# A change to a kernel

A Trainium2 kernel in Tile. Each change is traced through the code before it is run; then its result is given, and at the end why.

## The inputs

From the reference program:

~~~python
D_MODEL = 1024
BATCH = 1
SEQ = 1024
DEPTH = 1
CHUNK = 64
N_MIXERS = 2
SB_HEADS = 16
SB_HEAD_DIM = D_MODEL // SB_HEADS
Q_BLOCK = 128
LRU_WIDTH = D_MODEL
LRU_BLOCKS = 16
LRU_BLOCK_W = LRU_WIDTH // LRU_BLOCKS
LRU_C = 8.0
CONV_W = 4
D_FF = 2816
NORM_EPS = 1e-6
kernel_name = "macaron_stickbreak_rglru_hybrid"
_drawn_inputs = setup_inputs
def setup_inputs(seed: int = 0) -> dict:
    key = jax.random.key(seed)
    keys = iter(jax.random.split(key, 40))
    def normal(shape, scale):
        return jax.random.normal(next(keys), shape, jnp.float32) * scale
    def gain(n):
        return 1.0 + normal((n,), 0.02)
    def lam_init(n):
        a_c = jax.random.uniform(next(keys), (n,), jnp.float32, 0.9, 0.999)
        a = a_c ** (1.0 / LRU_C)
        return jnp.log(a) - jnp.log1p(-a)
    d, f, w = D_MODEL, D_FF, LRU_WIDTH
    p = {}
    p["x"] = normal((BATCH, SEQ, d), 1.0)
    p["l0_ff1_norm"] = gain(d)
    p["l0_ff1_w_in"] = normal((d, 2 * f), d ** -0.5)
    p["l0_ff1_w_out"] = normal((f, d), f ** -0.5)
    p["l0_mix_norm"] = gain(d)
    p["l0_sb_w_qkv"] = normal((d, 3 * SB_HEADS * SB_HEAD_DIM), d ** -0.5)
    p["l0_sb_q_norm"] = gain(SB_HEAD_DIM)
    p["l0_sb_k_norm"] = gain(SB_HEAD_DIM)
    p["l0_sb_w_o"] = normal((SB_HEADS * SB_HEAD_DIM, d), d ** -0.5)
    p["l0_ff2_norm"] = gain(d)
    p["l0_ff2_w_in"] = normal((d, 2 * f), d ** -0.5)
    p["l0_ff2_w_out"] = normal((f, d), f ** -0.5)
    p["l1_ff1_norm"] = gain(d)
    p["l1_ff1_w_in"] = normal((d, 2 * f), d ** -0.5)
    p["l1_ff1_w_out"] = normal((f, d), f ** -0.5)
    p["l1_mix_norm"] = gain(d)
    p["l1_lru_w_in"] = normal((d, 2 * w), d ** -0.5)
    p["l1_lru_conv_w"] = normal((CONV_W, w), CONV_W ** -0.5)
    p["l1_lru_conv_b"] = normal((w,), 0.01)
    p["l1_lru_w_r"] = normal((LRU_BLOCKS, LRU_BLOCK_W, LRU_BLOCK_W), LRU_BLOCK_W ** -0.5)
    p["l1_lru_b_r"] = normal((w,), 0.01)
    p["l1_lru_w_i"] = normal((LRU_BLOCKS, LRU_BLOCK_W, LRU_BLOCK_W), LRU_BLOCK_W ** -0.5)
    p["l1_lru_b_i"] = normal((w,), 0.01)
    p["l1_lru_lambda"] = lam_init(w)
    p["l1_lru_w_o"] = normal((w, d), w ** -0.5)
    p["l1_ff2_norm"] = gain(d)
    p["l1_ff2_w_in"] = normal((d, 2 * f), d ** -0.5)
    p["l1_ff2_w_out"] = normal((f, d), f ** -0.5)
    return p
def setup_inputs(seed=0):
    import zlib
    import numpy as np
    out = dict(_drawn_inputs(seed))
    spreads = {}
    factors = {'l0_ff1_norm': 5.878,
     'l0_mix_norm': 4.449,
     'l0_sb_q_norm': 8.0,
     'l0_sb_k_norm': 8.0,
     'l0_ff2_norm': 8.0}
    for name, (base, spread) in spreads.items():
        noise = np.random.default_rng([zlib.crc32(name.encode()), seed]).standard_normal(out[name].shape)
        drawn = base * np.exp(spread * noise) if base else spread * noise
        out[name] = __import__('jax').numpy.asarray(drawn.astype(out[name].dtype))
    for name, factor in factors.items():
        out[name] = (out[name] * factor).astype(out[name].dtype)
    return out
~~~

## The kernel

This version passes the check below.

~~~python
from contextlib import ExitStack, contextmanager
from functools import partial
import concourse.bass as bass
import concourse.tile as tile
from concourse import mybir
from concourse._compat import with_exitstack
from concourse.masks import make_identity
F32 = mybir.dt.float32
F32R = mybir.dt.float32r
I32 = mybir.dt.int32
AF = mybir.ActivationFunctionType
ALU = mybir.AluOpType
AX = mybir.AxisListType
PSUM = bass.MemoryType.PSUM
P = 128
T = 1024
D = 1024
F = 2816
H = 16
DH = 64
NT = T // P
KD = D // P
NJ = F // P
NP = H // 2
EPS = 1e-6
NHALF = 512
ORDER = (4, 5, 6, 7, 0, 1, 2, 3)
BANKS = {"bz": 3, "bq": 2, "bt": 2, "bo": 1, "ka": 2, "kc": 2, "kb": 4, "ma": 4, "mb": 4}
ON_POOL = {
    "k1", "last w5", "last w7", "w0", "w4", "w5", "wo0", "wo1", "wo2", "wo3", "wql0", "wql2", "wql3", "xl0",
    "xl2", "xl3", "xl4",
}
FILLS = ({2: 1, 1: 1, 0: 1, 8: 1}, {4: 1, 2: 2, 1: 1})
PLAN = (
    ("prep", 0, 1), ("use", 0, 1), ("prep", 1, 1), ("prep", 0, 0), ("prep", 1, 0), ("use", 0, 0),
    ("use", 1, 1), ("use", 1, 0),
)
PLAN_LAST = PLAN
RAW = 6
RH = 4
U_TILES = 18
PLACES = (0, 1, 2, 3, 9, 10, 11, 12, 4, 13, 14, 15, 5, 6, 7, 8)
IN_TURN = ("ka", "kc", "kb", "ma", "mb")
CHUNK = 256
NQ = NJ // 2
CHUNKS = ((0, 1), (2, 3), (4, 5), (6, 7), (8, 9), (10,))
SEVEN = (
    (5, "ma", True, (((0, 0), -1), ((0, 1), 1))),
    (1, "mb", True, (((0, 0), 1), ((1, 1), 1))),
    (4, "ma", True, (((1, 0), 1),)),
    (3, "mb", True, (((0, 1), 1), ((1, 1), 1))),
    (7, "ma", False, (((0, 0), 1),)),
    (2, "mb", True, (((1, 0), 1), ((1, 1), -1))),
    (6, "ma", True, (((1, 1), 1),)),
)
EARLY_CHUNKS = 3
BY_BLOCK = 3
SOON = 40
ON_POOL_H = {2: (1,), 6: (1, 3, 5)}
W_OF = {
    1: ((0, 0), (1, 1), "add"), 2: ((0, 0),), 3: ((0, 1), (1, 1), "subtract"), 4: ((1, 0), (0, 0), "subtract"),
    5: ((1, 1),), 6: ((0, 0), (0, 1), "add"), 7: ((1, 0), (1, 1), "add"),
}
H_OF = {
    1: ((0, 0), (1, 1), "add"), 2: ((0, 1), (1, 1), "add"), 3: ((0, 0),), 4: ((1, 1),), 5: ((0, 0), (1, 0), "add"),
    6: ((0, 1), (0, 0), "subtract"), 7: ((1, 0), (1, 1), "subtract"),
}
OFF = {"w": 0, "v": 20, "p": 60, "e": 0, "g": 5}
LAG = 1
SHARE = 7
EARLY = ("bq",)
ROUND = ("bq", "bt", "bq", "bt", "bo")
@with_exitstack
def macaron_kernel(ctx, tc, x, g1, w1_in, w1_out, gm, w_qkv, gq, gk, w_o, g2, w2_in, w2_out, out):
    nc = tc.nc
    act, dve, pool_e, pe, sp = nc.scalar, nc.vector, nc.gpsimd, nc.tensor, nc.sync
    cpool = ctx.enter_context(tc.tile_pool(name="cpool", bufs=1))
    dram = ctx.enter_context(tc.tile_pool(name="dram", bufs=1, space=bass.MemoryType.DRAM))
    turn = [0]
    place = {"u": 0, "rp": 0, "raw": 0, "rh": 0}
    def lane(name):
        return pool_e if name in ON_POOL else dve
    @contextmanager
    def pools(*names, side=None):
        with ExitStack() as s:
            yield {n: s.enter_context(tc.tile_pool(name=n, bufs=2, side=side, reuse_waits="tile")) for n in names}
    psum = []
    @contextmanager
    def banks(name):
        with tc.tile_pool(name=name, bufs=1, space=PSUM, reuse_waits="tile") as p:
            psum.append((p, {}))
            yield
            psum.pop()
    @contextmanager
    def sooner(n):
        n = min(n, tc.cur_priority)
        tc.cur_priority -= n
        yield
        tc.cur_priority += n
    def bank(tag):
        p, used = psum[-1]
        if tag not in IN_TURN:
            return p.tile([P, NHALF], F32, name=tag, bufs=BANKS[tag])
        i = used[tag] = (used.get(tag, -1) + 1) % BANKS[tag]
        return p.tile([P, NHALF], F32, name=f"{tag}{i}", bufs=1)
    def any_bank(tags=ROUND):
        turn[0] += 1
        return bank(tags[turn[0] % len(tags)])
    ident = cpool.tile([P, P], F32, name="ident")
    make_identity(nc, ident)
    below = cpool.tile([P, 16], F32, name="below")
    xh = cpool.tile([P, KD, T], F32R, name="xh")
    xl = cpool.tile([P, KD, T], F32R, name="xl")
    above = cpool.tile([P, 112], F32, name="above")
    pool_e.memset(below, 0.0)
    pool_e.memset(above, 0.0)
    x_keep = [dram.tile([T, D], F32, name=f"x_keep{i}") for i in range(2)]
    o_keep = dram.tile([NP * P, T], F32, name="o_keep")
    def split(raw, hi, lo, engine=None):
        act.activation(hi, raw, AF.Copy)
        (engine or dve).tensor_tensor(lo, raw, hi.bitcast(F32), op=ALU.subtract)
    def rsqrt(pool, ss, inv_n):
        shape = list(ss.shape)
        a = pool.tile(shape, F32, name="rs_a")
        ha = pool.tile(shape, F32, name="rs_ha")
        u = pool.tile(shape, F32, name="rs_u")
        y = pool.tile(shape, F32, name="rs_y")
        dve.tensor_scalar(a, ss, inv_n, EPS, op0=ALU.mult, op1=ALU.add)
        dve.tensor_scalar(y.bitcast(I32), a.bitcast(I32), -0.5, -550020641.0, op0=ALU.mult, op1=ALU.add)
        dve.tensor_scalar(ha, a, 0.5, None, op0=ALU.mult)
        for _ in range(3):
            dve.tensor_tensor(u, y, ha, op=ALU.mult)
            dve.tensor_tensor(u, u, y, op=ALU.mult)
            dve.scalar_tensor_tensor(out=y, in0=u, scalar=1.5, in1=y, op0=ALU.subtract, op1=ALU.mult)
        return y
    def load_gain(pl, g):
        t = pl["xs"].tile([P, D], F32, name="gain", bufs=1)
        sp.dma_start(t, g.broadcast_to([P, D]))
        return t
    HALVES = [slice(c * NHALF, (c + 1) * NHALF) for c in range(2)]
    def rows(tb):
        return slice(tb * P, (tb + 1) * P)
    def squares(pl, row, tbs, ss, halves=(0, 1)):
        for i, tb in enumerate(tbs):
            for h in halves:
                junk = pl["hs"].tile([P, NHALF], F32, name="hs", bufs=1)
                act.activation(junk, row(tb, h), AF.Square, accum_out=ss[:, i, h : h + 1])
    def norm(pl, row, tbs, gain, ss=None):
        n = len(tbs)
        if ss is None:
            ss = pl["xs"].tile([P, n, 2], F32, name="ss")
            squares(pl, row, tbs, ss)
        st = pl["xs"].tile([P, n], F32, name="st")
        dve.tensor_tensor(st, ss[:, :, 0], ss[:, :, 1], op=ALU.add)
        r = rsqrt(pl["xs"], st, 1.0 / D)
        turns = []
        for i, tb in enumerate(tbs):
            xs = pl["xs"].tile([P, D], F32, name="xs")
            for h in range(2):
                dve.scalar_tensor_tensor(
                    out=xs[:, HALVES[h]], in0=row(tb, h), scalar=r[:, i : i + 1], in1=gain[:, HALVES[h]],
                    op0=ALU.mult, op1=ALU.mult,
                )
            turns.append(partial(turned, xs, tb))
        return turns
    def turned(xs, tb, bk, tl=None):
        for d in range(2):
            tp = bank(bk)
            for k in range(4):
                pe.transpose(tp[:, k * P : (k + 1) * P], xs[:, (4 * d + k) * P : (4 * d + k + 1) * P], ident)
            dst = (slice(None), slice(4 * d, 4 * d + 4), slice(tb * P, (tb + 1) * P))
            tp = tp.rearrange("p (k c) -> p k c", c=P)
            split(tp, xh[dst], xl[dst])
            if tl is None:
                continue
            q = (slice(None), slice(None), slice(tb % 4 * P, (tb % 4 + 1) * P))
            t1, t2, t3, t4 = (t[q] for t in tl)
            if tb >= 4:
                act.activation(t4 if d else t1, tp, AF.Copy)
            elif d == 0:
                act.activation(t3, tp, AF.Copy)
                dve.tensor_tensor(t1, tp, t1, op=ALU.subtract)
            else:
                dve.tensor_tensor(t3, tp, t3, op=ALU.subtract)
                dve.tensor_tensor(t2, tp, t1, op=ALU.subtract)
                pool_e.tensor_tensor(t4, t4, t2, op=ALU.subtract)
    def mm3(dst, pairs, start=True, stop=True, onto=False):
        n = len(pairs)
        for i, ((ah, al), (bh, bl)) in enumerate(pairs):
            pe.matmul(dst, ah, bh, start=start and i == 0, stop=False, skip_group_check=onto)
            pe.matmul(dst, ah, bl, start=False, stop=False, skip_group_check=onto)
            pe.matmul(dst, al, bh, start=False, stop=stop and i == n - 1, skip_group_check=onto)
    def mixed(pl):
        return [pl[f"tl{i}"].tile([P, 4, NHALF], F32, name=f"tl{i}", bufs=1) for i in range(4)]
    def in_turn(pl, name, n, shape, dt):
        i = place[name] % n
        place[name] += 1
        return pl[f"{name}{i}"].tile(shape, dt, name=name, bufs=1)
    def raw_tile(pl):
        return in_turn(pl, "raw", RAW, [P, D], F32)
    def stream(pl, w_in, q, part):
        c0 = part * F + q * 2 * P
        halves = []
        for d in range(2):
            raw = raw_tile(pl).rearrange("p (k c) -> p k c", k=4)
            sp.dma_start(
                raw, w_in[d * NHALF : (d + 1) * NHALF, c0 : c0 + 2 * P].rearrange("(k p) c -> p k c", p=P)
            )
            halves.append(raw)
        return halves
    def columns(raw, j):
        return raw[:, :, j * P : (j + 1) * P]
    def operand_raw(pl, w_out, keep, m, c):
        qs = CHUNKS[c]
        n = len(qs)
        w_q = w_out.rearrange("(q j p) c -> p q j c", j=2, p=P)
        parts = []
        for j, h in W_OF[m][:2]:
            parts.append(raw_tile(pl).rearrange("p (q c) -> p q c", q=2)[:, :n])
            sp.dma_start(parts[-1], w_q[:, qs[0] : qs[0] + n, j, HALVES[h]])
        h = in_turn(pl, "rh", RH, [P, D], F32) if "rh0" in pl else raw_tile(pl)
        parts.append(h.rearrange("p (q c) -> p q c", q=2)[:, :n])
        sp.dma_start(parts[-1], keep[m][c])
        return parts
    def u_tile(pl):
        return in_turn(pl, "u", U_TILES, [P, 4, P], F32R)
    def small(pl, name):
        return pl[name].tile([P, NHALF], F32, name=name, bufs={"s": 5, "sf": 4, "g": 5, "h": 8}[name])
    def unit(pl, src, engine):
        hi, lo = u_tile(pl), u_tile(pl)
        split(src, hi, lo, engine)
        return hi, lo
    T0, T1 = HALVES[1], HALVES[0]
    def first_pair(pl, raws, turns):
        place["u"] = 0
        us = {
            (j, part): [unit(pl, columns(raws[part][d], j), pool_e) for d in range(2)]
            for j in range(2)
            for part in range(2)
        }
        turns = list(turns)
        hb = {}
        for t, c in ((0, T0), (1, T1)):
            ps = {key: bank("ka" if key[1] == 0 else "kc") for key in us}
            for c0 in range(0, NHALF, CHUNK):
                cc = slice(c.start + c0, c.start + c0 + CHUNK)
                for key, w in us.items():
                    if key == (1, 1) and turns:
                        turns.pop(0)()
                    mm3(
                        ps[key][:, c0 : c0 + CHUNK],
                        [
                            ((w[k // 4][0][:, k % 4], w[k // 4][1][:, k % 4]), (xh[:, k, cc], xl[:, k, cc]))
                            for k in range(KD)
                        ],
                    )
            for j in range(2):
                g, h = small(pl, "h"), small(pl, "h")
                act.activation(g, ps[j, 0], AF.Silu)
                dve.tensor_tensor(h, ps[j, 1], g, op=ALU.mult)
                hb[j, t] = h
        return hb
    def ffn_in(pl, w_in, keep, tl, hb, right, last):
        def put(q, hb):
            c = next(i for i, qs in enumerate(CHUNKS) if q in qs)
            for m in (3, 4, 1, 2, 6, 5, 7):
                of = H_OF[m]
                src = hb[of[0]]
                if len(of) == 3:
                    src = small(pl, "h")
                    dve.tensor_tensor(src, hb[of[0]], hb[of[1]], op=getattr(ALU, of[2]))
                sp.dma_start(keep[m][c][:, q - CHUNKS[c][0], :], src)
        parts = []
        for i in (0, 1, 3):
            hi, lo = (pl[f"t{i}{n}"].tile([P, 4, NHALF], F32R, name=f"t{i}{n}", bufs=1) for n in "hl")
            for k in (slice(0, 2), slice(2, 4)):
                split(tl[i][:, k], hi[:, k], lo[:, k])
            parts.append([(hi[:, k], lo[:, k]) for k in range(4)])
        split(tl[2], xh[:, 0:4, T1], xl[:, 0:4, T1])
        right.close()
        def quarter(d, c):
            return [(xh[:, 4 * d + k, c], xl[:, 4 * d + k, c]) for k in range(4)]
        b11, b21, b22 = quarter(0, T0), quarter(1, T0), quarter(1, T1)
        t1, t2, t4 = parts
        t3 = quarter(0, T1)
        def prepare(raw):
            a11, a12, a21, a22 = (columns(raw[d], j) for j in range(2) for d in range(2))
            f = {}
            us = {}
            def mix(n, x, y, op):
                f[n] = small(pl, "sf").rearrange("p (k c) -> p k c", c=P)
                dve.tensor_tensor(f[n], x, y, op=op)
            us["a11"] = unit(pl, a11, pool_e)
            mix("s1", a21, a22, ALU.add)
            us["s1"] = unit(pl, f["s1"], pool_e)
            mix("s2", f["s1"], a11, ALU.subtract)
            us["a12"] = unit(pl, a12, pool_e)
            us["s2"] = unit(pl, f["s2"], pool_e)
            mix("s4", a12, f["s2"], ALU.subtract)
            us["s4"] = unit(pl, f["s4"], pool_e)
            mix("s3", a11, a21, ALU.subtract)
            us["s3"] = unit(pl, f["s3"], pool_e)
            us["a22"] = unit(pl, a22, pool_e)
            return us
        def product(b, w, xs, fresh):
            mm3(b, [((w[0][:, k], w[1][:, k]), xs[k]) for k in range(4)], start=fresh, onto=not fresh)
        def seven(us, result):
            def copy(b):
                s = small(pl, "s")
                act.activation(s, b, AF.Copy)
                return s
            def out(j, t, b, s):
                dve.tensor_tensor(result(j, t), b, s, op=ALU.add)
            a, c = bank("ka"), bank("kc")
            product(a, us["a11"], b11, True)
            s1 = copy(a)
            product(c, us["s1"], t1, True)
            s5 = copy(c)
            b = bank("kb")
            product(b, us["a12"], b21, True)
            out(0, 0, b, s1)
            product(a, us["s2"], t2, False)
            s2 = copy(a)
            product(c, us["s4"], b22, False)
            out(0, 1, c, s2)
            product(a, us["s3"], t3, False)
            s3 = copy(a)
            out(1, 1, a, s5)
            b = bank("kb")
            product(b, us["a22"], t4, True)
            out(1, 0, b, s3)
        more = ExitStack()
        pl = pl | more.enter_context(pools("sf", "s", "g", side="right"))
        before = hb
        for q in range(1, NQ):
            gs, hb = {}, {}
            def gate(j, t):
                gs[j, t] = small(pl, "g")
                return gs[j, t]
            def up(j, t):
                hb[j, t] = small(pl, "h")
                return hb[j, t]
            with sooner(SOON if q == 1 else 0):
                us = prepare(stream(pl, w_in, q, 0))
            seven(us, gate)
            if q == 1:
                put(0, before)
            for g in gs.values():
                act.activation(g, g, AF.Silu)
            us = prepare(stream(pl, w_in, q, 1))
            if q == NQ - 1:
                last()
            seven(us, up)
            for k, h in hb.items():
                pool_e.tensor_tensor(h, h, gs[k], op=ALU.mult)
            put(q, hb)
        more.close()
    def ffn_out(pl, w_out, keep, x_from, ahead, at):
        place["rp"] = 0
        x_sb = [pl[f"x{h}"].tile([P, NT, NHALF], F32, name=f"x{h}", bufs=1) for h in range(2)]
        def room(n):
            i = PLACES[place["rp"] % len(PLACES)]
            place["rp"] += 1
            return pl[f"rp{i}"].tile([P, 2, NHALF], F32R, name="rp", bufs=1)[:, :n]
        def operands(m, c):
            n = len(CHUNKS[c])
            *w, h = ahead.pop((m, c), None) or operand_raw(pl, w_out, keep, m, c)
            if len(w) == 2:
                dve.tensor_tensor(w[0], w[0], w[1], op=getattr(ALU, W_OF[m][2]))
            wh, wl, hh, hl = (room(n) for _ in range(4))
            split(w[0], wh, wl, pool_e)
            split(h, hh, hl, pool_e if c in ON_POOL_H.get(m, ()) else dve)
            return (wh, wl), (hh, hl)
        def load(th, h):
            for tb in range(4 * (1 - th), 4 * (1 - th) + 4):
                sp.dma_start(x_sb[h][:, tb, :], x_from[rows(tb), HALVES[h]])
        open_banks = {}
        loaded = set()
        for m, tag, fresh, goes in SEVEN:
            last = m == SEVEN[-1][0]
            if fresh:
                open_banks[tag] = [bank(tag) for _ in range(4)]
            bs = open_banks[tag]
            ops = [operands(m, c) for c in range(len(CHUNKS))]
            for (th, h), _ in goes:
                if (th, h) not in loaded:
                    load(th, h)
                    loaded.add((th, h))
            def add(ts, cs):
                for c in cs:
                    (wh, wl), (hh, hl) = ops[c]
                    for i, q in enumerate(CHUNKS[c]):
                        for t in ts:
                            s = slice(t * P, (t + 1) * P)
                            mm3(
                                bs[t], [((hh[:, i, s], hl[:, i, s]), (wh[:, i], wl[:, i]))],
                                fresh and q == 0, q == NQ - 1, not fresh,
                            )
            n = len(CHUNKS) - BY_BLOCK if last else len(CHUNKS)
            for c in range(n):
                add(range(4), [c])
                at(x_sb, m, c)
            for t in range(4):
                add([t], range(n, len(CHUNKS)))
                for (th, h), sign in goes:
                    xc = x_sb[h][:, 4 * (1 - th) + t, :]
                    dve.scalar_tensor_tensor(
                        out=xc, in0=bs[t], scalar=0.5 * sign, in1=xc, op0=ALU.mult, op1=ALU.add
                    )
                if last:
                    at(x_sb, m, f"block {t}")
            at(x_sb, m, "end")
    def keeps(name):
        return {
            m: [dram.tile([P, len(qs), NHALF], F32, name=f"{name}_{m}_{c}") for c, qs in enumerate(CHUNKS)]
            for m in range(1, 8)
        }
    STREAM = (*(f"u{i}" for i in range(U_TILES)), "h")
    SECOND = (*(f"rh{i}" for i in range(RH)), *(f"rp{i}" for i in range(len(PLACES))), "x0", "x1")
    RAWS = [f"raw{i}" for i in range(RAW)]
    MIXED = [f"tl{i}" for i in (0, 1, 3, 2)]
    SPLIT = [f"t{i}{n}" for i in (0, 1, 3) for n in "hl"]
    def early(pl, w_out, keep, ahead):
        for c in range(EARLY_CHUNKS):
            m = SEVEN[0][0]
            ahead[m, c] = operand_raw(pl, w_out, keep, m, c)
    keep = keeps("k1")
    pending = []
    with pools(*RAWS) as pr:
        ops = {}
        right = ExitStack()
        tl = mixed(right.enter_context(pools(*MIXED, side="right")))
        with banks("ps1"), pools(*STREAM) as pa:
            with pools("x") as px, pools("xs", "hs", side="right") as pl:
                rows_of = {}
                def load_x(tbs):
                    for tb in tbs:
                        rows_of[tb] = px["x"].tile([P, D], F32, name="x", bufs=NT)
                        sp.dma_start(rows_of[tb], x[rows(tb), :])
                def normed(tbs):
                    pending.extend(norm(pl, lambda tb, h: rows_of[tb][:, HALVES[h]], tbs, gain))
                def turn_rows(tbs):
                    while pending:
                        pending.pop(0)("kb", tl)
                    if tbs:
                        normed(tbs)
                load_x(ORDER[:2])
                gain = load_gain(pl, g1)
                ahead = [stream(pr, w1_in, 0, 0)]
                load_x(ORDER[2:4])
                ahead.append(stream(pr, w1_in, 0, 1))
                load_x(ORDER[4:])
                normed(ORDER[:2])
                turn_rows(ORDER[2:4])
                hb = first_pair(
                    pa | pr, ahead, [lambda i=i: turn_rows(ORDER[i : i + 2]) for i in (4, 6, 8)]
                )
            with pools(*SPLIT) as pt:
                ffn_in(pa | pr | pt, w1_in, keep, tl, hb, right, lambda: early(pr, w1_out, keep, ops))
        norms = ExitStack()
        pn = norms.enter_context(pools("xs", "hs", side="right"))
        with banks("ps2"), pools(*SECOND) as pl:
            gain_m = load_gain(pn, gm)
            half = pn["xs"].tile([P, 4, 2], F32, name="half", bufs=1)
            def at(x_sb, m, where):
                def row(tb, h):
                    return x_sb[h][:, tb, :]
                def store(tbs, hs):
                    for tb in tbs:
                        for h in hs:
                            sp.dma_start(x_keep[0][rows(tb), HALVES[h]], row(tb, h))
                def turn_rows(bk, n):
                    for _ in range(n):
                        pending.pop(0)(bk)
                if (m, where) == (7, "end"):
                    pending.extend(norm(pn, row, (4, 5), gain_m))
                    store((4, 5, 6, 7), (0, 1))
                elif (m, where) == (2, 3):
                    turn_rows("ma", 2)
                elif (m, where) == (2, "end"):
                    squares(pn, row, range(4), half, (0,))
                    pending.extend(norm(pn, row, (6, 7), gain_m))
                    store(range(4), (0,))
                elif (m, where) == (6, 2):
                    turn_rows("mb", 2)
                elif m == 6 and str(where).startswith("block"):
                    t = int(where[-1])
                    if len(pending) == 2:
                        turn_rows("mb", 1)
                    squares(pn, row, (t,), half[:, t : t + 1], (1,))
                    pending.extend(norm(pn, row, (t,), gain_m, half[:, t : t + 1]))
                    store((t,), (1,))
            ffn_out(pl | pr, w1_out, keep, x, ops, at)
    on_banks = ExitStack()
    on_banks.enter_context(banks("psa"))
    with pools(
        "raw_qkv", "wq1", "wq0", "wq2", "qk1", "qk0", "vst0", "sq", "vst1", "st1", "st0", "om", "w", "first", "th", "o"
    ) as pl:
        first = pl["first"].tile([P, T], F32, name="first", bufs=1)
        pool_e.memset(first, 0.0)
        dve.tensor_copy(first[:, :P], ident)
        g_sb = []
        for nm, src in (("gq", gq), ("gk", gk)):
            t = cpool.tile([P, 1], F32, name=nm + "_sb")
            sp.dma_start(t, src)
            g_sb.append(t)
        def qkv_weights(p):
            wh, wl = {}, {}
            for k0 in (4, 0) if p == 0 else (0, 4):
                wq = pl[f"wq{(2 * p + k0 // 4) % 3}"]
                h_ = wq.tile([P, 4, 3 * P], F32R, name="wqh", bufs=1)
                l_ = wq.tile([P, 4, 3 * P], F32R, name="wql", bufs=1)
                for k in range(k0, k0 + 4, 2):
                    raw = pl["raw_qkv"].tile([P, 2, 3, P], F32, name="raw_qkv")
                    src = w_qkv[k * P : (k + 2) * P, :].rearrange("(k p) (a c) -> p k a c", p=P, a=3)
                    for i in range(2):
                        sp.dma_start(raw[:, i], src[:, i, :, p * P : (p + 1) * P])
                    ks = slice(k - k0, k - k0 + 2)
                    raw = raw.rearrange("p k a c -> p k (a c)")
                    split(raw, h_[:, ks], l_[:, ks], lane(f"wql{k // 2}") if p else pool_e)
                for k in range(4):
                    wh[k0 + k], wl[k0 + k] = h_[:, k, :], l_[:, k, :]
            return wh, wl
        def qkv(p, state):
            wh, wl = qkv_weights(p)
            vst = state["v"] = pl[f"vst{p % 2}"].tile([P, NT, 4, DH], F32R, name="vst", bufs=1)
            for half in (1, 0):
                b4 = range(half * 4, half * 4 + 4)
                qk = pl[f"qk{half}"].tile([P, 4, 6, DH], F32, name=f"qk{half}", bufs=1)
                state["qk", half] = qk
                ssq = pl["sq"].tile([P, 4, 4], F32, name="ssq")
                for i, tb in enumerate(b4):
                    ps = bank("bq" if p else "bz")[:, : 3 * P]
                    t = rows(tb)
                    mm3(ps, [((xh[:, k, t], xl[:, k, t]), (wh[k], wl[k])) for k in range(KD)])
                    with sooner(OFF["e"]):
                        sq = pl["sq"].tile([P, 4, DH], F32, name="sq")
                        act.activation(qk[:, i, 0:2].rearrange("p a b -> p (a b)"), ps[:, :P], AF.Copy)
                        pk = ps[:, P : 2 * P].rearrange("p (a b) -> p a b", b=DH)
                        pk = pk.unsqueeze(2).to_broadcast([P, 2, 2, DH])
                        act.activation(qk[:, i, 2:6].rearrange("p (a c) b -> p a c b", c=2), pk, AF.Copy)
                        act.activation(sq.rearrange("p a b -> p (a b)"), ps[:, : 2 * P], AF.Square)
                        pv = ps[:, 2 * P :].rearrange("p (a b) -> p a b", b=DH)
                        vh = vst[:, tb, 0:4:3, :]
                        act.activation(vh, pv, AF.Copy)
                        dve.tensor_tensor(vst[:, tb, 1:3, :], pv, vh.bitcast(F32), op=ALU.subtract)
                        dve.tensor_reduce(out=ssq[:, i, :], in_=sq, axis=AX.X, op=ALU.add)
                        if i == 3:
                            r = rsqrt(pl["sq"], ssq.rearrange("p a b -> p (a b)"), 1.0 / DH)
                            r = r.rearrange("p (a b) -> p a b", b=4)
                            qv = qk[:, :, 0:2, :]
                            rq = r[:, :, 0:2].unsqueeze(3).to_broadcast([P, 4, 2, DH])
                            lane(f"q{half}").tensor_tensor(qv, qv, rq, op=ALU.mult)
                            for hd in range(2):
                                kv = qk[:, :, 2 + 2 * hd : 4 + 2 * hd, :].rearrange("p a c b -> p a (c b)")
                                rk = r[:, :, 2 + hd : 3 + hd].to_broadcast([P, 4, P])
                                lane(f"k{half}").tensor_tensor(kv, kv, rk, op=ALU.mult)
                    yield
        def prep(hd, half, state):
            qk = state["qk", half]
            def turn(a0):
                tp = bank("bz")
                for i in range(4):
                    src = qk[:, i, a0 : a0 + 2, :].rearrange("p a b -> p (a b)")
                    pe.transpose(tp[:, i * P : (i + 1) * P], src, ident)
                return tp
            def parts(tp, g, hi, lo):
                act.activation(hi, tp, AF.Copy, scale=g)
                dve.scalar_tensor_tensor(out=lo, in0=tp, scalar=g, in1=hi.bitcast(F32), op0=ALU.mult, op1=ALU.subtract)
            if hd == 0:
                tp = turn(0)
                for i in range(2):
                    own, other = slice(i * DH, (i + 1) * DH), slice((1 - i) * DH, (2 - i) * DH)
                    q_s = state["q", i, half] = pl[f"st{half}"].tile([P, NHALF], F32R, name=f"q_s{half}")
                    parts(tp[own], g_sb[0][own], q_s[own], q_s[other])
            kh_s = pl[f"st{half}"].tile([P, NHALF], F32R, name=f"kh_s{half}")
            kl_s = pl[f"st{half}"].tile([P, NHALF], F32R, name=f"kl_s{half}")
            state["k", hd, half] = kh_s, kl_s
            parts(turn(2 + 2 * hd), g_sb[1], kh_s, kl_s)
        def weights(state, hd, half, fill):
            w = []
            for tb in range(half * 4, half * 4 + 4):
                with sooner(OFF["w"]):
                    L = T - tb * P
                    wt = pl["w"].tile([P, L], F32, name=f"w{tb}", bufs=1)
                    om = pl["om"].tile([P, T], F32, name="om")
                    q = state["q", hd, half][:, (tb % 4) * P : (tb % 4 + 1) * P]
                    for kb in range(half, 2):
                        s0 = max(tb * P, kb * NHALF)
                        n = (kb + 1) * NHALF - s0
                        c0 = s0 - tb * P
                        off = P if n == P else 0
                        z = bank("bz")
                        keys = slice(s0 - off - kb * NHALF, NHALF)
                        pe.matmul(z[:, : off + n], q, state["k", hd, kb][0][:, keys], start=True, stop=False)
                        pe.matmul(z[:, : off + n], q, state["k", hd, kb][1][:, keys], start=False, stop=True)
                        act.activation(om[:, c0 : c0 + n], z[:, off : off + n], AF.Sigmoid, scale=-0.125)
                        act.activation(wt[:, c0 : c0 + n], z[:, off : off + n], AF.Sigmoid, scale=0.125)
                    pool_e.memset(wt[:, 0:1], 0.0)
                    dve.tensor_tensor_scan(om[:, :L], om[:, :L], first[:, :L], initial=0.0, op0=ALU.mult, op1=ALU.max)
                    lane(f"{state['last']}w{tb}").tensor_tensor(wt[:, 1:], wt[:, 1:], om[:, : L - 1], op=ALU.mult)
                    w.append(wt)
                fill(hd, tb)
            return w
        def values(state, p, hd, half, w):
            own = slice(hd * DH, (hd + 1) * DH)
            other = slice((1 - hd) * DH, (2 - hd) * DH)
            tb0 = half * 4
            if hd == 0:
                state["o", half] = pl["o"].tile([P, NHALF], F32, name=f"o{half}", bufs=1)
            o = state["o", half]
            with sooner(OFF["v"]):
                ot = bank("bo")
                for sb in range(NT - 1, tb0 - 1, -1):
                    n_tb = min(4, sb - tb0 + 1)
                    n = n_tb * P
                    tp = bank("bt")
                    for i in range(n_tb):
                        c = (sb - tb0 - i) * P
                        pe.transpose(tp[:, i * P : (i + 1) * P], w[i][:, c : c + P], ident)
                    th = pl["th"].tile([P, NHALF], F32R, name="th")
                    tl = pl["th"].tile([P, NHALF], F32R, name="tl")
                    if n_tb == 1:
                        pool_e.memset(th[:, P : 2 * P].bitcast(F32), 0.0)
                        pool_e.memset(tl[:, P : 2 * P].bitcast(F32), 0.0)
                    split(tp[:, :n], th[:, :n], tl[:, :n])
                    n = max(n, 2 * P)
                    vv = state["v"][:, sb, 2 * hd : 2 * hd + 2, :].rearrange("p a b -> p (a b)")
                    pe.matmul(ot[:, :n], vv, th[:, :n], start=sb == NT - 1, stop=False)
                    pe.matmul(ot[:, :n], vv, tl[:, :n], start=False, stop=sb == tb0)
                tmp = pl["o"].tile([P, NHALF], F32, name="o_tmp", bufs=1)
                act.activation(tmp[own, :], ot[other, :], AF.Copy)
                dve.tensor_tensor(o[own, :], ot[own, :], tmp[own, :], op=ALU.add)
            if hd == 1 and p < NP - 2:
                sp.dma_start(o_keep[rows(p), HALVES[half]], o)
            elif hd == 1:
                split(o, xh[:, p, HALVES[half]], xl[:, p, HALVES[half]])
        states = [{"last": "last " if p == NP - 1 else ""} for p in range(NP)]
        steps = [qkv(p, states[p]) for p in range(NP)]
        for _ in steps[0]:
            if pending:
                pending.pop(0)("bt")
        norms.close()
        late = []
        for p in range(NP):
            def fill(hd, tb):
                if p + 1 < NP:
                    for _ in range(FILLS[hd].get(tb, 0)):
                        next(steps[p + 1], None)
            for what, hd, half in PLAN if p < NP - 1 else PLAN_LAST:
                if what == "prep":
                    with sooner(OFF["p"]):
                        prep(hd, half, states[p])
                    continue
                w = weights(states[p], hd, half, fill)
                late.append((states[p], p, hd, half, w))
                if len(late) > LAG:
                    values(*late.pop(0))
                fill(hd, 8 + half)
            if p + 1 < NP:
                for _ in steps[p + 1]:
                    pass
        for a in late:
            values(*a)
    right = ExitStack()
    tl = mixed(right.enter_context(pools(*MIXED, side="right")))
    keep = keeps("k2")
    after = ExitStack()
    pr = after.enter_context(pools(*RAWS))
    pn = norms.enter_context(pools("xs", "hs", side="right"))
    with pools("pb", "pa", "x0", "pc", "x1") as pl:
        pl = pl | pr | pn
        x_sb = [pl[f"x{h}"].tile([P, NT, NHALF], F32, name=f"x{h}", bufs=1) for h in range(2)]
        def out_weights(c, k, name):
            raw = raw_tile(pl)
            sp.dma_start(
                raw.rearrange("p (k c) -> p k c", k=2),
                w_o[k * P : (k + 2) * P, c].rearrange("(k p) c -> p k c", p=P),
            )
            h_, l_ = (pl[name].tile([P, D], F32R, name=name, bufs=4) for _ in range(2))
            split(raw, h_, l_, lane(f"wo{k // 2}") if c is HALVES[0] else dve)
            return [(h_[:, s], l_[:, s]) for s in HALVES]
        def project(tb, ks, h, tags):
            o = any_bank(tags)
            t = rows(tb)
            mm3(o, [((xh[:, k, t], xl[:, k, t]), wo[k]) for k in ks])
            dve.tensor_tensor(x_sb[h][:, tb, :], o, x_sb[h][:, tb, :], op=ALU.add)
        wo = []
        for k in range(0, NP, 2):
            wo += out_weights(HALVES[0], k, "pa" if k < 4 else "pb")
            for i in range(k, min(k + 2, NP - 2)):
                ro = raw_tile(pl)
                sp.dma_start(ro, o_keep[rows(i), :])
                split(ro, xh[:, i, :], xl[:, i, :], lane(f"xl{i}"))
        for tb in ORDER:
            sp.dma_start(x_sb[0][:, tb, :], x_keep[0][rows(tb), HALVES[0]])
        with sooner(OFF["g"]):
            for tb in ORDER:
                project(tb, range(SHARE), 0, EARLY)
        for tb in ORDER:
            sp.dma_start(x_sb[1][:, tb, :], x_keep[0][rows(tb), HALVES[1]])
        gain = load_gain(pl, g2)
        for tb in ORDER:
            project(tb, range(SHARE, NP), 0, ROUND)
        wo = []
        for k in range(0, NP, 2):
            wo += out_weights(HALVES[1], k, "pc" if k < 4 else "pa")
        ahead = [stream(pr, w2_in, 0, part) for part in range(2)]
        for i, tb in enumerate(ORDER):
            project(tb, range(NP), 1, ("bt",))
            while pending:
                pending.pop(0)("bq", tl)
            for h, c in enumerate(HALVES):
                sp.dma_start(x_keep[1][rows(tb), c], x_sb[h][:, tb, :])
            if i % 2:
                pending.extend(norm(pl, lambda tb, h: x_sb[h][:, tb, :], ORDER[i - 1 : i + 1], gain))
    on_banks.close()
    def turn_rest():
        while pending:
            pending.pop(0)("kb", tl)
        norms.close()
    ops = {}
    with banks("ps3"), pools(*STREAM) as pa:
        hb = first_pair(pa | pr, ahead, [turn_rest])
        with pools(*SPLIT) as pt:
            ffn_in(pa | pr | pt, w2_in, keep, tl, hb, right, lambda: early(pr, w2_out, keep, ops))
    with banks("ps4"), pools(*SECOND) as pl:
        def at(x_sb, m, where):
            tbs, hs = (), ()
            if (m, where) == (7, "end"):
                tbs, hs = (4, 5, 6, 7), (0, 1)
            elif (m, where) == (2, "end"):
                tbs, hs = range(4), (0,)
            elif m == 6 and str(where).startswith("block"):
                tbs, hs = (int(where[-1]),), (1,)
            for tb in tbs:
                for h in hs:
                    sp.dma_start(out[rows(tb), HALVES[h]], x_sb[h][:, tb, :])
        ffn_out(pl | pr, w2_out, keep, x_keep[1], ops, at)
    after.close()
def kernel(**inputs):
    import numpy as np
    import concourse.bacc as bacc
    from concourse.bass_utils import run_bass_kernel_spmd
    def row(g):
        return np.asarray(g).reshape(1, D)
    def twice(g):
        return np.ascontiguousarray(np.concatenate([g, g]).reshape(P, 1))
    arrays = {
        "x": np.ascontiguousarray(np.asarray(inputs["x"])[0, ::-1]),
        "g1": row(inputs["l0_ff1_norm"]),
        "w1_in": inputs["l0_ff1_w_in"],
        "w1_out": inputs["l0_ff1_w_out"],
        "gm": row(inputs["l0_mix_norm"]),
        "w_qkv": inputs["l0_sb_w_qkv"],
        "gq": twice(inputs["l0_sb_q_norm"]),
        "gk": twice(inputs["l0_sb_k_norm"]),
        "w_o": inputs["l0_sb_w_o"],
        "g2": row(inputs["l0_ff2_norm"]),
        "w2_in": inputs["l0_ff2_w_in"],
        "w2_out": inputs["l0_ff2_w_out"],
    }
    arrays = {k: np.ascontiguousarray(v) for k, v in arrays.items()}
    nc = bacc.Bacc("TRN2", target_bir_lowering=False, num_devices=1, dynamic_dma_scratch_size=2048)
    aps = {
        k: nc.dram_tensor(k, v.shape, mybir.dt.from_np(v.dtype), kind="ExternalInput").ap()
        for k, v in arrays.items()
    }
    aps["out"] = nc.dram_tensor("out", (T, D), F32, kind="ExternalOutput").ap()
    with tile.TileContext(nc) as tc:
        macaron_kernel(tc, **aps)
    r = run_bass_kernel_spmd(nc, [arrays], core_ids=[0])
    return np.ascontiguousarray(r.results[0]["out"][::-1])[None]
~~~

## The check

Each version is built for the chip and then run in the instruction-level simulator with its race detector on. The run must end, and the outputs must be finite and agree with the reference within bounds. A version can fail by a data race, a semaphore race, a deadlock, NaN or inf, wrong values, a read of memory that it has not written, or a refusal by the build. The simulator fills memory that was never written with NaN and refuses most reads of bytes that still belong to an earlier tile. Tile gives a tile its slot at its first write; tiles of one tag take their slots in the order in which the code first writes them, while other ready work may be reordered; a deadlock over slots is found when the kernel is built.

## Change 1, to the kernel above

~~~diff
--- before.py
+++ after.py
@@ -38,8 +38,9 @@
 PLAN_LAST = PLAN
 RAW = 6
 RH = 4
+H_TILES = 8
 U_TILES = 18
-PLACES = (0, 1, 2, 3, 9, 10, 11, 12, 4, 13, 14, 15, 5, 6, 7, 8)
+PLACES = (0, 1, 2, 3, 9, 10, 11, 12, 4, 13, 14, 15, 8, 5, 7, 6)
 IN_TURN = ("ka", "kc", "kb", "ma", "mb")
 CHUNK = 256
 NQ = NJ // 2
@@ -77,7 +78,7 @@
     cpool = ctx.enter_context(tc.tile_pool(name="cpool", bufs=1))
     dram = ctx.enter_context(tc.tile_pool(name="dram", bufs=1, space=bass.MemoryType.DRAM))
     turn = [0]
-    place = {"u": 0, "rp": 0, "raw": 0, "rh": 0}
+    place = {"u": 0, "rp": 0, "raw": 0, "rh": 0, "h": 0}
     def lane(name):
         return pool_e if name in ON_POOL else dve
     @contextmanager
@@ -225,14 +226,16 @@
     def u_tile(pl):
         return in_turn(pl, "u", U_TILES, [P, 4, P], F32R)
     def small(pl, name):
-        return pl[name].tile([P, NHALF], F32, name=name, bufs={"s": 5, "sf": 4, "g": 5, "h": 8}[name])
+        if name == "h":
+            return in_turn(pl, "h", H_TILES, [P, NHALF], F32)
+        return pl[name].tile([P, NHALF], F32, name=name, bufs={"s": 5, "sf": 4, "g": 5}[name])
     def unit(pl, src, engine):
         hi, lo = u_tile(pl), u_tile(pl)
         split(src, hi, lo, engine)
         return hi, lo
     T0, T1 = HALVES[1], HALVES[0]
     def first_pair(pl, raws, turns):
-        place["u"] = 0
+        place["u"] = place["h"] = 0
         us = {
             (j, part): [unit(pl, columns(raws[part][d], j), pool_e) for d in range(2)]
             for j in range(2)
@@ -255,7 +258,8 @@
                         ],
                     )
             for j in range(2):
-                g, h = small(pl, "h"), small(pl, "h")
+                h = small(pl, "h")
+                g = pl[f"h{place['h'] + 3}"].tile([P, NHALF], F32, name="g1", bufs=1)
                 act.activation(g, ps[j, 0], AF.Silu)
                 dve.tensor_tensor(h, ps[j, 1], g, op=ALU.mult)
                 hb[j, t] = h
@@ -415,7 +419,7 @@
             m: [dram.tile([P, len(qs), NHALF], F32, name=f"{name}_{m}_{c}") for c, qs in enumerate(CHUNKS)]
             for m in range(1, 8)
         }
-    STREAM = (*(f"u{i}" for i in range(U_TILES)), "h")
+    STREAM = (*(f"u{i}" for i in range(U_TILES)), *(f"h{i}" for i in range(H_TILES)))
     SECOND = (*(f"rh{i}" for i in range(RH)), *(f"rp{i}" for i in range(len(PLACES))), "x0", "x1")
     RAWS = [f"raw{i}" for i in range(RAW)]
     MIXED = [f"tl{i}" for i in (0, 1, 3, 2)]
~~~

### Trace

1. The hunks in order.
 - Constants: `H_TILES = 8` is new, and the tail of `PLACES` changes from 5, 6, 7, 8 to 8, 5, 7, 6, which affects the `rp{i}` pools in `ffn_out`.
 - `place` gains the key `"h"`.
 - `small(pl, "h")` now takes one tile from pool `h{i}` through `in_turn`, in place of eight buffers of tag `h` in one pool.
 - `first_pair` resets `place["h"]`.
 - In `first_pair`, `h` is taken first, and `g` becomes a tile named `g1` in pool `h{place['h'] + 3}`.
 - `STREAM` lists pools `h0` to `h7` in place of `h`.

2. `PLACES`: is it still a permutation? It reads 0, 1, 2, 3, 9, 10, 11, 12, 4, 13, 14, 15, 8, 5, 7, 6, which is every index from 0 to 15 once. `room(n)` still uses `i = PLACES[place["rp"] % len(PLACES)]`, and all `rp` pools hold one [P, 2, NHALF] tile. Each operand takes four consecutive places, wh, wl, hh, hl, and they remain distinct. Closed by that line: only the physical position of the last four moves.

3. The indices in `first_pair`. `place["u"] = place["h"] = 0`.
 - First trip (t=0, j=0): `h = small(pl, "h")` takes `h0` and place becomes 1, so `g` is in `h4`.
 - (t=0, j=1): h1 and h5.
 - (t=1, j=0): h2 and h6.
 - Last (t=1, j=1): h3 and h7.
 All keys exist in `STREAM`, and `first_pair` receives `pa | pr`, so there is no missing pool. `small` with other names still finds "s", "sf" and "g" in its dictionary; the "g" pool is opened by `more` and is unrelated to `g1`. Closed.

4. Are `g` and `h` written before they are read? `act.activation(g, ps[j, 0], AF.Silu)` writes all of `g`; `dve.tensor_tensor(h, ps[j, 1], g, op=ALU.mult)` reads one PSUM operand and one SBUF operand and writes all of `h`. Engines and operands are as before; only one tensor input is in PSUM, which agrees with the Trainium skill's PSUM page. Closed.

5. Can the rotation deadlock? After `first_pair`, `place["h"]` is 4, with hb (0,0)=h0, (1,0)=h1, (0,1)=h2, (1,1)=h3.
 - At q=1, `put(0, before)` goes through m in 3, 4, 1, 2, 6, 5, 7. The mixes are m=1 in h4, 2 in h5, 6 in h6, 5 in h7 and 7 in h0.
 - Slot h0 holds (0,0), whose last reader is m=5, `(0, 0), (1, 0)`; m=7 reads (1,0) and (1,1). So h0 is freed by an earlier instruction.
 - The four `up` tiles then take h1, h2, h3, h4; their old readers all precede them.
 - `put(1, hb)` takes h5, h6, h7, h0, h1. The `seven` order of `out` makes (0,0)=h1, (0,1)=h2, (1,1)=h3, (1,0)=h4. The m=7 mix overwrites (0,0), last read by m=5 before it.
 - A later trip advances nine places each time, so the same distances hold up to q=10. No slot waits on an instruction placed after its own first write. Closed.

6. Does `g1` share bytes with `h4` to `h7`? The tile is `pl[f"h{place['h'] + 3}"].tile([P, NHALF], F32, name="g1", bufs=1)`, while the rotating tile of that pool has `name=name`, that is "h". The passing code keeps differently named tiles of one pool live together: `wqh` and `wql` in pool `wq{n}`, both with `bufs=1`, are both read by one `mm3`; w0 to w7 in pool "w" do likewise. So a name is a tag with its own slot, and `g1` does not share the slot of "h". Pools `h4` to `h7` therefore hold two slots of 512 × 4 = 2048 bytes each. The h family needs 8 × 2048 + 4 × 2048 = 24576 bytes, against 16384 before: growth of 8192 bytes per partition.

7. Is there room for 8192 bytes? The tightest place is `with pools(*SPLIT) as pt` inside the STREAM block, because `right.close()` comes only after the t-tiles are produced in `ffn_in`. Bytes per partition:
 - `cpool`: ident 512, below 64, above 448, xh 32768, xl 32768; 66560.
 - `RAWS`: 6 × 4096 = 24576; running total 91136.
 - `MIXED`: 4 × (4 × 512 × 4) = 32768; 123904.
 - u pools: 18 × 2048 = 36864; 160768.
 - `SPLIT`: 6 × 8192 = 49152; 209920.
 - h before: 16384, total 226304. After: 24576, total 234496.

8. What is the limit? The Trainium skill's SBUF page gives 224 KiB active per partition, 229376 bytes, before the descriptor scratch. Here `dynamic_dma_scratch_size=2048`; if 2048 bytes per partition are reserved, 227328 remain. The old total of 226304 fits with about 1 KiB to spare, which agrees with the passing version. The new total of 234496 is above even the whole 229376, by 5120 bytes, and 7168 above the reduced limit. The small `gq_sb` and `gk_sb` tiles, left out of the sum, only add to it.

9. Could lifetimes save it? The STREAM pools are opened by `with banks("ps1"), pools(*STREAM) as pa:` and stay open over both `first_pair` and `ffn_in`. `g1` is dead by then, but its slot belongs to pools `h4` to `h7`, which are still open when SPLIT is opened. MIXED must still hold the sources that `split(tl[i][:, k], ...)` reads while SPLIT is being written, so those two cannot overlay either.

10. Another tight place is checked likewise: in `first_pair`, the x pool is 8 × 4096 = 32768, gain 4096, xs 2 × 4096 = 8192, hs 2048, and the small rsqrt tiles a few hundred. Without SPLIT, 160768 + 24576 + 32768 + 14336 = 232448 and more, also over 229376. Before the change it was 224256 and fitted. So the overflow arises in at least two places of the first FFN, and the SPLIT one again in the second FFN.

11. Weighing: indices, rotation and operand rules close; the space does not. The separate name `g1` adds four 2 KiB slots to a layout with about 1 KiB free. The allocation would be met before any instruction runs, on every schedule. The remaining doubt is whether the builder overlays differently named tiles of one pool, which the passing code's simultaneous `bufs=1` tiles speak against. The forecast is that the build refuses the kernel for lack of SBUF space.

Verdict before the run: the build refuses it (chance of passing: 7 in 100).

### Result

The version was refused by the build.

~~~text
ValueError: Not enough space for pool "xs" with 12.375 kb per partition, max_allocated=0 in MemoryType.SB. There was 8.78125 kb per partition left
  Pool allocated at kernel.py:87
  line 775, in kernel: macaron_kernel(tc, **aps)
~~~

## Trying a fix

Step 10 found this, on step 6's separate `g1` slots. The refused "xs" needs 12.375 kb: `gain` 4, two `xs` 8, small tiles 0.375. Only 8.78125 kb is left; the four extra slots take 8. Naming the tile "h" returns them and keeps the chosen pools.

~~~diff
--- before.py
+++ after.py
@@ -260,5 +260,5 @@
             for j in range(2):
                 h = small(pl, "h")
-                g = pl[f"h{place['h'] + 3}"].tile([P, NHALF], F32, name="g1", bufs=1)
+                g = pl[f"h{place['h'] + 3}"].tile([P, NHALF], F32, name="h", bufs=1)
                 act.activation(g, ps[j, 0], AF.Silu)
                 dve.tensor_tensor(h, ps[j, 1], g, op=ALU.mult)
~~~

Eight 2 KiB slots remain, as in the passing kernel, so 16.78125 kb should be free where "xs" and "hs" need 14.375, and the `SPLIT` total is the old one. The new sharing is in `h4` to `h7`: each gate is read by its multiply before the mixes of `put(0, before)` and the `up` tiles write there, so no wait points forward. The reordered `PLACES` tail, never run so far, is the main remaining risk. Chance of passing: 92 in 100.

The patched version passed the check.

The pass confirms that the shared name frees enough room and that the rotation through `h4` to `h7`, now with the gates in it, holds in this check. The patch cures the fault for the check; the version was not run on a chip. It gives up only the gates' separate slots. The pass covers the reordered `PLACES` tail together with the rest, so no run tested that tail alone.

## Why change 1 failed

Slots are shared by tag within one pool, and a tile's name is its default tag; a second name therefore adds a slot even where the first tile is dead. The rule comes from Tile's allocation, and the refusal and the pass bear it out. Before the change, `small(pl, "h")` gave `g` and `h` alike one of the eight buffers of the single tag "h", so the gates needed no room of their own.

On a chip. The build refuses this version, so no program exists and nothing reaches a chip.

The trace in hindsight. Step 6 decided it. One clause is false: step 2 says that the last four places of `PLACES` move, but 7 keeps its position and only three move. Nothing in the verdict rests on it.

The sum that the message bears out is step 10's, with `xs` and `hs` as the last pools. Step 11 leans on the SPLIT total of 234496 bytes, which is larger but opened later; the build did not get that far.

The result settles the doubt in step 11: differently named tiles of one pool are not overlaid when each has its name as its default tag. It also supports step 8's assumed limit: about 213 KiB open plus 8.78125 left is about 221.8 KiB, just under 222. The patched version builds, so the old SPLIT total fits as step 8 says.

To carry over. When a change places a new tile in an existing pool, check its name as well as its pool, since a different name, where it is the default tag, adds a slot; then total the open pools at each point where SBUF was already nearly full.
